# A change to a kernel

A Trainium2 kernel in raw Bass. Each change is traced through the code before it is run; then its result is given, and at the end why.

## The inputs

From the reference program:

~~~python
D_MODEL = 1024
BATCH = 1
SEQ = 1024
DEPTH = 1
HEAD_DIM = 64
N_Q_HEADS = D_MODEL // HEAD_DIM
N_KV_HEADS = 2
GQA_GROUP = N_Q_HEADS // N_KV_HEADS
WINDOW = 128
ATTN_WIDTH = N_Q_HEADS * HEAD_DIM
KV_WIDTH = N_KV_HEADS * HEAD_DIM
N_BUCKETS = 32
MAX_DISTANCE = 128
SGU_WIDTH = D_MODEL
SGU_GROUPS = 8
SGU_GROUP_DIM = SGU_WIDTH // SGU_GROUPS
CHUNK = 128
N_BRANCHES = 2
EPS = 1e-6
NEG_INF = -1e30
SPLITS = (ATTN_WIDTH, KV_WIDTH, KV_WIDTH, ATTN_WIDTH, SGU_WIDTH, SGU_WIDTH, SGU_WIDTH, D_MODEL, D_MODEL)
IN_COLS = 2 * ATTN_WIDTH + 2 * KV_WIDTH + 3 * SGU_WIDTH + N_BRANCHES * D_MODEL
kernel_name = "hybrid_swa_sink_gmlp_gated_block"
_drawn_inputs = setup_inputs
def setup_inputs(seed: int = 0) -> dict:
    key = jax.random.key(seed)
    ks = jax.random.split(key, 16)
    f32 = jnp.float32
    nrm = lambda k, shape, s: jax.random.normal(k, shape, f32) * s
    return {
        "x": nrm(ks[0], (BATCH, SEQ, D_MODEL), 1.0),
        "rel_bias": nrm(ks[1], (N_BUCKETS, N_Q_HEADS), 0.5),
        "pre_norm": 1.0 + nrm(ks[2], (DEPTH, D_MODEL), 0.05),
        "post_norm": 1.0 + nrm(ks[3], (DEPTH, D_MODEL), 0.05),
        "w_in": nrm(ks[4], (DEPTH, D_MODEL, IN_COLS), D_MODEL ** -0.5),
        "sinks": nrm(ks[5], (DEPTH, N_Q_HEADS), 0.5),
        "sgu_ln_g": 1.0 + nrm(ks[6], (DEPTH, SGU_WIDTH), 0.05),
        "sgu_ln_b": nrm(ks[7], (DEPTH, SGU_WIDTH), 0.02),
        "w_spatial": nrm(ks[8], (DEPTH, SGU_GROUPS, CHUNK, CHUNK), CHUNK ** -0.5),
        "b_spatial": 1.0 + nrm(ks[9], (DEPTH, SGU_GROUPS, CHUNK), 0.1),
        "w_branch_a": nrm(ks[10], (DEPTH, ATTN_WIDTH, D_MODEL), ATTN_WIDTH ** -0.5),
        "w_branch_b": nrm(ks[11], (DEPTH, SGU_WIDTH, D_MODEL), SGU_WIDTH ** -0.5),
        "w_out": nrm(ks[12], (DEPTH, D_MODEL, D_MODEL), D_MODEL ** -0.5),
    }
def setup_inputs(seed=0):
    import zlib
    import numpy as np
    out = dict(_drawn_inputs(seed))
    spreads = {}
    factors = {'sinks': 8.0, 'sgu_ln_g': 2.929, 'sgu_ln_b': 7.314}
    for name, (base, spread) in spreads.items():
        noise = np.random.default_rng([zlib.crc32(name.encode()), seed]).standard_normal(out[name].shape)
        drawn = base * np.exp(spread * noise) if base else spread * noise
        out[name] = __import__('jax').numpy.asarray(drawn.astype(out[name].dtype))
    for name, factor in factors.items():
        out[name] = (out[name] * factor).astype(out[name].dtype)
    return out
~~~

## The kernel

This version passes the check below. Parts that the changes do not touch are left out, as marked.

~~~python
import numpy as np
import concourse.bass as bass
from concourse import mybir
from contextlib import ExitStack
P = 128
D_MODEL = 1024
SEQ = 1024
HEAD_DIM = 64
N_HEADS = D_MODEL // HEAD_DIM
N_KV = 2
KT = D_MODEL // P
NT = SEQ // P
# ... lines 13 to 26 left out
V_COL = K_COL + N_KV * HEAD_DIM
GA_COL = V_COL + N_KV * HEAD_DIM
# ... lines 29 to 82 left out
def build(nc, x, rel_bias, pre_norm, post_norm, w_in, sinks, sgu_ln_g, sgu_ln_b,
# ... lines 84 to 99 left out
    tb_d = nc.dram_tensor("tb_d", [KT, P, SEQ], f32)
    ga_d = nc.dram_tensor("ga_d", [KT, P, SEQ], f32)
    gb_d = nc.dram_tensor("gb_d", [KT, P, SEQ], f32)
    v_d = nc.dram_tensor("v_d", [P, 2 * NT * P], i32)
    bias_d = nc.dram_tensor("bias_d", [N_HEADS, BIAS_ROW], f32)
    skew_d = nc.dram_tensor("skew_d", [N_HEADS, P, BIAS_ROW], f32)
    with ExitStack() as ctx:
        def sb(name, shape, dt=f32, scope=ctx):
            return scope.enter_context(nc.sbuf_tensor(name, shape, dt))
        def sem(name):
            return ctx.enter_context(nc.semaphore(name))
        ident = sb("ident", [P, P])
        before = sb("before", [P, P])
        neg_half = sb("neg_half", [P, 1])
        ssq = sb("ssq", [P, 2])
        msq = sb("msq", [P, 2])
        rstd = sb("rstd", [P, 2])
        ssq_o = sb("ssq_o", [P, 2 * NT])
        msq_o = sb("msq_o", [P, NT])
        rstd_o = sb("rstd_o", [P, NT])
        bn6 = sb("bn6", [P, 12])
        mean_var = sb("mean_var", [P, 2])
        var_eps = sb("var_eps", [P, 1])
        ln_rstd = sb("ln_rstd", [P, 1])
        g_col = sb("g_col", [P, KT])
        b_col = sb("b_col", [P, KT])
        sink_b = sb("sink_b", [P, N_HEADS])
        neg_max = sb("neg_max", [P, NT])
        row_sum = sb("row_sum", [P, NT])
        inv_den = sb("inv_den", [P, NT])
        with ExitStack() as s_pairs:
            mv = sb("mv", [P, 7 * 2 * OPW], f32r, s_pairs)
            w_hi = sb("w_hi", [P, 7 * HALF], f32r, s_pairs)
            w_lo = sb("w_lo", [P, 7 * HALF], f32r, s_pairs)
            raw = [sb(f"raw{i}", [P, 1024], f32, s_pairs) for i in range(3)]
            sums = sb("sums", [P, 4 * HALF], f32, s_pairs)
            ev = sb("ev", [P, 4 * HALF], f32, s_pairs)
            c12 = sb("c12", [P, HALF], f32, s_pairs)
            c22 = sb("c22", [P, HALF], f32, s_pairs)
            with ExitStack() as s0:
                b12 = sb("b12", [P, 2 * OPW], f32r, s0)
                ws_st = sb("ws_st", [P, KT * 2 * P], f32r, s0)
                x_both = sb("x_both", [P, 2 * D_MODEL], f32, s0)
                mix_b = [sb(f"mix_b{b}", [P, KT * P], f32, s0) for b in range(2)]
                pre_b = sb("pre_b", [P, D_MODEL], f32, s0)
                wsp = sb("wsp", [P, KT * P], f32, s0)
            with ExitStack() as s1:
                prob = [sb(f"prob{b}", [P, 2 * SINK_W], f32, s1) for b in range(3)]
                o_tmp = [sb(f"o_tmp{b}", [P, 256], f32, s1) for b in range(2)]
                gate = [sb(f"gate{b}", [P, SEQ], f32, s1) for b in range(2)]
                v_st = sb("v_st", [P, 2 * NT * P], f32r, s1)
                with ExitStack() as lands:
                    v_tmp = sb("v_tmp", [P, 2 * NT * P], f32r, lands)
                pt_pack = [sb(f"pt_pack{b}", [P, 512], f32r, s1) for b in range(2)]
                pt_prev = [sb(f"pt_prev{b}", [P, 512], f32r, s1) for b in range(2)]
                neg_s = sb("neg_s", [P, 4 * SINK_W], f32, s1)
                bias_t = sb("bias_t", [P, 512], f32, s1)
                k_hi = sb("k_hi", [P, SEQ], f32r, s1)
                k_lo = sb("k_lo", [P, SEQ], f32r, s1)
                q_st = [sb(f"q_st{h}", [P, SEQ], f32r, s1) for h in range(2)]
            with ExitStack() as s2:
                right0 = sb("right0", [P, 2 * OPW], f32r, s2)
                g_a = sb("g_a", [P, 2 * OPW], f32, s2)
                ub = sb("ub", [P, 4096], f32, s2)
        with ExitStack() as s3:
            right1 = sb("right1", [P, 2 * OPW], f32r, s3)
            w_a = sb("w_a", [P, 2 * OPW], f32, s3)
            left = [sb(f"left{b}", [P, 2 * OPW], f32r, s3) for b in range(2)]
            w_b = sb("w_b", [P, 2 * OPW], f32, s3)
            acc_a = sb("acc_a", [P, 2 * OPW], f32, s3)
            acc_b = sb("acc_b", [P, 2 * OPW], f32, s3)
            p1 = sb("p1", [P, OPW], f32, s3)
            p7 = sb("p7", [P, OPW], f32, s3)
            p74 = sb("p74", [P, OPW], f32, s3)
            t3 = sb("t3", [P, OPW], f32, s3)
            s3_buf = sb("s3_buf", [P, OPW], f32, s3)
            tb = [sb(f"tb{b}", [P, OPW], f32, s3) for b in range(2)]
            post_b = sb("post_b", [P, D_MODEL], f32, s3)
            sb("below_g_b", [P, 4 * OPW], f32, s3)
            g_b = sb("g_b", [P, 2 * OPW], f32, s3)
# ... lines 180 to 186 stand in the diff
        bank_d = (*ps_a, ps_b, ps_c)
        right = (right0, right1)
        x_in = [sem(f"x_in{b}") for b in range(2)]
        pre_in, bs_in, wsp_in = sem("pre_in"), sem("bs_in"), sem("wsp_in")
        small_in, bias_out, skew_out = sem("small_in"), sem("bias_out"), sem("skew_out")
        made = sem("made")
        ssq_ok, msq_ok, rstd_ok, h_ok, tr_done = sem("ssq_ok"), sem("msq_ok"), sem("rstd_ok"), sem("h_ok"), sem("tr_done")
        hs_hi, hs_lo, hc_ok = sem("hs_hi"), sem("hs_lo"), sem("hc_ok")
        hc_out = [sem(f"hc_out{b}") for b in range(2)]
        vb_in = [sem(f"vb_in{b}") for b in range(4)]
        vb_hi_ok, vb_lo_ok = sem("vb_hi_ok"), sem("vb_lo_ok")
        unit_done = sem("unit_done")
        gelu_ok = [sem(f"gelu_ok{b}") for b in range(2)]
        wsh_ok, wsl_ok, rw_done, bmat_ok, bmat_out = (
            sem("wsh_ok"), sem("wsl_ok"), sem("rw_done"), sem("bmat_ok"), sem("bmat_out"))
        var_ok, lnr_ok, vn_ok, vnh_ok, vnl_ok = sem("var_ok"), sem("lnr_ok"), sem("vn_ok"), sem("vnh_ok"), sem("vnl_ok")
        mix_done, mix_lo_out, mix_ok = sem("mix_done"), sem("mix_lo_out"), sem("mix_ok")
        mix_out = [sem(f"mix_out{b}") for b in range(2)]
        raw_in = [sem(f"raw_in{i}") for i in range(3)]
        kvh_ok, kvl_ok, k_done, v_done = sem("kvh_ok"), sem("kvl_ok"), sem("k_done"), sem("v_done")
        khi_ok, klo_ok, k_out, k_in = sem("khi_ok"), sem("klo_ok"), sem("k_out"), sem("k_in")
        vf_ok, vt_done, vs_ok, vd_ok, vhi_ok, vlo_ok, v_out, v_in = (
            sem("vf_ok"), sem("vt_done"), sem("vs_ok"), sem("vd_ok"), sem("vhi_ok"), sem("vlo_ok"), sem("v_out"), sem("v_in"))
        h_in = [sem(f"h_in{b}") for b in range(2)]
        t_ok, thi_ok, tlo_ok = sem("t_ok"), sem("thi_ok"), sem("tlo_ok")
        prod = sem("prod")
        sum_ok, whi_ok, wlo_ok = sem("sum_ok"), sem("whi_ok"), sem("wlo_ok")
        ev_ok, c11_ok, c22_ok, c21_ok = sem("ev_ok"), sem("c11_ok"), sem("c22_ok"), sem("c21_ok")
        qh_ok, ql_ok = sem("qh_ok"), sem("ql_ok")
        gt_ok, gate_ok = sem("gt_ok"), sem("gate_ok")
        bias_in = sem("bias_in")
        sink_ok = sem("sink_ok")
        scores_ok, scores_used, exp_ok, inv_ok, prob_ok = (
            sem("scores_ok"), sem("scores_used"), sem("exp_ok"), sem("inv_ok"), sem("prob_ok"))
        pt_done, ptl_ok, pt_ok, values_ok = sem("pt_done"), sem("ptl_ok"), sem("pt_ok"), sem("values_ok")
        otmp_ok, oadd_ok, og_ok = sem("otmp_ok"), sem("oadd_ok"), sem("og_ok")
        ga_out = [sem(f"ga_out{h}") for h in range(2)]
        mt_ok = sem("mt_ok")
        mt_e1, mt_e2 = [sem(f"mt_e1_{b}") for b in range(2)], [sem(f"mt_e2_{b}") for b in range(2)]
        mt_c12, mt_c22 = sem("mt_c12"), sem("mt_c22")
        mix_in, bmat_in = [sem(f"mix_in{b}") for b in range(2)], sem("bmat_in")
        mm_ok, gu_ok, um_ok, tg_ok, uprod_ok = sem("mm_ok"), sem("gu_ok"), sem("um_ok"), sem("tg_ok"), sem("uprod_ok")
        gb_out = [sem(f"gb_out{b}") for b in range(2)]
        sq = sem("sq")
        a_in = {q: sem(f"a_in{q}") for q in (11, 12, 21, 22)}
        g_in = {q: sem(f"g_in{q}") for q in (11, 12, 21, 22)}
        ta_in = {q: sem(f"ta_in{q}") for q in (11, 12, 21, 22)}
        tb_in = {q: sem(f"tb_in{q}") for q in (11, 12, 21, 22)}
        lh_ok, ll_pool, ll_dve, rh_ok, rl_ok, s_sum, t_sum = (
            sem("lh_ok"), sem("ll_pool"), sem("ll_dve"), sem("rh_ok"), sem("rl_ok"), sem("s_sum"), sem("t_sum"))
        p1_ok, p7_ok, p74_ok, c_ok, gated_ok = sem("p1_ok"), sem("p7_ok"), sem("p74_ok"), sem("c_ok"), sem("gated_ok")
        post_in, xr_in, osq_ok, oms_ok, ors_ok, ow_ok, os_ok, op_ok, oy_ok, y_out = (
            sem("post_in"), sem("xr_in"), sem("osq_ok"), sem("oms_ok"), sem("ors_ok"), sem("ow_ok"), sem("os_ok"),
            sem("op_ok"), sem("oy_ok"), sem("y_out"))
        dve_own, pool_own = sem("dve_own"), sem("pool_own")
        block = ctx.enter_context(nc.Block())
        def slot(i):
            return mv[:, bass.ds(i * 2 * OPW, 2 * OPW)]
        def h_part(k, t):
            if k < 4:
                return slot(0) if t < 4 else b12[:, :]
            return slot(1) if t < 4 else slot(6)
        def vb_hi_tile(k):
            return mv[:, bass.ds(2 * 2 * OPW + k * 1024, 1024)]
        def vb_lo_tile(k):
            return mv[:, bass.ds(2 * 2 * OPW + 8192 + k * 1024, 1024)]
        e1 = (ev[:, 0:HALF], ev[:, HALF:2 * HALF])
        e2 = (ev[:, 2 * HALF:3 * HALF], ev[:, 3 * HALF:4 * HALF])
        v_buf = (ev[:, 0:1024], ev[:, 1024:2048])
        junk = c12[:, :].bitcast(bf16)
        hc = (sums[:, 0:1024], sums[:, 1024:2048])
        land = (raw[0][:, :], raw[1][:, :], raw[2][:, :], ev[:, 1024:2048])
        VN = 5 * HALF
        vn_hi, vn_lo = w_hi[:, VN:VN + 1024], w_lo[:, VN:VN + 1024]
        k_w, v_w = slice(0, 1024), slice(1024, 2048)
        ws4 = ws_st[:, :].rearrange("p (g x t) -> p g x t", g=KT, x=2)
        x_b = (x_both[:, 0:D_MODEL], x_both[:, D_MODEL:2 * D_MODEL])
        h_buf = (pre_b[:, :], wsp[:, :], raw[2][:, :], raw[0][:, :], raw[1][:, :], pre_b[:, :], wsp[:, :], raw[0][:, :])
        t_tmp = (sums[:, :], x_both[:, :])
        k_tmp = (q_st[0], q_st[1])
        bias_row, rel_t = c22[0:N_HEADS, 0:BIAS_ROW], c22[0:N_HEADS, BIAS_ROW:BIAS_ROW + N_BUCKETS]
        ones = b12[:, 0:P]
        S1h, S2h = slice(0, HALF), slice(HALF, 2 * HALF)
        def head(blk, h):
            return slice(blk % 4 * 2 + h, blk % 4 * 2 + h + 1)
# ... lines 272 to 324 left out
        def _(sp):
# ... lines 326 to 429 left out
            def rows(t, cols):
                return out[0, bass.ds(t * P, P), cols]
            def load_bias(p):
                if p == 0:
                    sp.wait_ge(skew_out, 16)
                else:
                    sp.wait_ge(scores_used, 8 * p)
# ... lines 437 to 447 left out
            def load_k(kv):
                rows_kv = slice(kv * HEAD_DIM, (kv + 1) * HEAD_DIM)
                for x, dst in enumerate((k_hi, k_lo)):
                    for h in range(2):
                        sp.dma_start(dst[h * HEAD_DIM:(h + 1) * HEAD_DIM, :].bitcast(i32), k_d[x, rows_kv, :]).then_inc(k_in, 16)
# ... lines 453 to 509 left out
            def y_store(r, h):
                sp.dma_start(rows(r, slice(h * HALF, (h + 1) * HALF)), x_r[r][:, h * HALF:(h + 1) * HALF]).then_inc(y_out, 16)
# ... lines 512 to 612 left out
        def _(pe):
            def vb_mms(t, first, last):
                b = t % 2
                for m in range(first, last):
# ... lines 617 to 619 left out
                    ins = nc.tensor.matmul(acc[b][:, hf * HALF:(hf + 1) * HALF], left, right, start=(m < 2), stop=(m >= 46),
                                           skip_group_check=True)
                return ins
            def transpose_h(t):
                pe.wait_ge(h_ok, t + 1)
                for k in range(KT):
                    ins = nc.tensor.transpose(ps_t[:, k * P:(k + 1) * P], x_b[t % 2][:, k * P:(k + 1) * P], ident[:, :])
                ins.then_inc(tr_done, 1)
            def mix(t):
# ... lines 629 to 635 left out
                for g in range(KT):
                    c = slice(g * P, (g + 1) * P)
                    o = (ps_m, ps_t)[g // 4][:, g % 4 * 2 * P:(g % 4 + 1) * 2 * P]
                    nc.tensor.matmul(o, vn_hi[:, c], ws_st[:, g * 2 * P:(g + 1) * 2 * P], start=True, stop=False,
                                     skip_group_check=True)
                    ins = nc.tensor.matmul(o[:, 0:P], vn_lo[:, c], ws_st[:, g * 2 * P:g * 2 * P + P], start=False, stop=True,
                                           skip_group_check=True)
# ... lines 643 to 658 left out
                vb_mms(t, 12, 26)
                if t < NT - 1:
                    pe.wait_ge(mix_ok, t - 1)
                    pe.wait_ge(hc_ok, t + 1)
                    transpose_h(t + 1)
                vb_mms(t, 26, 48).then_inc(unit_done, 1)
            def vb_tile(t, k, first=0, last=3):
                for part in range(first, last):
                    if k == 0 and part < 2:
                        pe.wait_ge((hs_hi, hs_lo)[part], t + 1)
                    if part == 0:
                        pe.wait_ge(vb_hi_ok, k + 1)
                    if part == 2:
                        wait_vb_lo(pe, k)
                    ins = vb_mms(t, 6 * k + 2 * part, 6 * k + 2 * part + 2)
                return ins
            def kv_mms(b, cols, first, last):
                for m in range(first, last):
                    k, x, hf = m // 6, (m % 6) // 2, m % 2
                    w = slice(cols.start + k * P, cols.start + (k + 1) * P)
                    right = h_part(k, 4 * hf)[:, bass.ds((OPW if x == 1 else 0) + (k % 4) * HALF, HALF)]
                    ins = nc.tensor.matmul(acc[b][:, hf * HALF:(hf + 1) * HALF], (w_lo if x == 2 else w_hi)[:, w], right,
                                           start=(m < 2), stop=(m >= 46), skip_group_check=True)
                return ins
            def wait_c12_read(n):
                if kind(n) == "M":
                    pe.wait_ge(mt_ok, 4 * (n // 2) + 3)
                if kind(n) == "Q":
                    pe.wait_ge(ql_ok, 2 * (n // 2) + 2)
                if kind(n) == "U":
                    pe.wait_ge(gu_ok, 2 * (n - FIRST_U) + 2)
            def wait_c11_read(n):
                if kind(n) == "M":
                    pe.wait_ge(mt_ok, 4 * (n // 2) + 1)
                if kind(n) == "Q":
                    pe.wait_ge(ql_ok, 2 * (n // 2) + 1)
                if kind(n) == "U":
                    pe.wait_ge(gu_ok, 2 * (n - FIRST_U) + 1)
            def product_waits(n, x):
                pe.wait_ge(whi_ok, SPLIT[n, x])
                if n == 0 and x == 6:
                    pe.wait_ge(tlo_ok, 4)
                if x == 1:
                    if n >= 2:
                        wait_c12_read(n - 2)
                    elif n == 0:
                        pe.wait_ge(khi_ok, 1)
                        pe.wait_ge(klo_ok, 1)
                if x == 2:
                    if n:
                        wait_c11_read(n - 1)
                    else:
                        pe.wait_ge(vf_ok, 1)
                if x == 6:
                    pe.wait_ge(ev_ok, 3 * n + 1)
                if x == 7 and n:
                    pe.wait_ge(c21_ok, n)
                if x == 5:
                    pe.wait_ge(ev_ok, 3 * n + 2)
                if x == 3:
                    pe.wait_ge(ev_ok, 3 * n + 3)
                if x == 4:
                    pe.wait_ge(c22_ok, n + 1)
            def product_mms(n, x, first, last):
                bank = {1: ps_a[n % 2], 6: ps_a[n % 2], 5: ps_a[n % 2], 3: ps_a[n % 2], 2: ps_b, 7: ps_c, 4: ps_c}[x]
                right = slot(RIGHT[x])
                left = LEFT[x] * HALF
                for m in range(first, last):
                    y, k = m // 4, m % 4
                    if m == 8:
                        pe.wait_ge(wlo_ok, SPLIT[n, x])
                    ins = nc.tensor.matmul(bank, (w_lo if y == 2 else w_hi)[:, left + k * P:left + (k + 1) * P],
                                           right[:, (OPW if y == 1 else 0) + k * HALF:(OPW if y == 1 else 0) + (k + 1) * HALF],
                                           start=(m == 0 and x in (1, 2, 7)), stop=(m == 11), skip_group_check=True)
                return ins
            def scores(p, blk):
                s = 8 * p + blk
                if blk in (0, 4):
                    pe.wait_ge(ql_ok, 2 * p + (1 if blk == 0 else 2))
                if p in (0, HEAD_PAIRS // 2) and blk == 0:
# ... lines 739 to 750 stand in the diff
                pe.wait_ge(prob_ok, s + 1)
                if s:
                    pe.wait_ge(ptl_ok, s)
                for h in range(2):
                    ins = nc.tensor.transpose(ps_p[:, h * P:(h + 1) * P], prob[blk % 3][:, h * SINK_W:h * SINK_W + P],
                                              ident[:, :])
                ins.then_inc(pt_done, 1)
            def values(p, blk):
                pe.wait_ge(pt_ok, 8 * p + blk + 1)
                if p == 0 and blk == 0:
                    pe.wait_ge(vlo_ok, 2)
                if p == HEAD_PAIRS // 2 and blk == 0:
                    pe.wait_ge(v_in, 16)
                g = 4 * p + blk // 2
                if blk % 2 == 0 and g >= 2:
                    pe.wait_ge(oadd_ok, g - 1)
                o = ps_m[:, (blk // 2 % 2) * 512:(blk // 2 % 2 + 1) * 512].rearrange(
                    "p (h c) -> p h c", h=2)[:, :, (blk % 2) * P:(blk % 2 + 1) * P]
                kbs = (0,) if blk == 0 else (0, 1)
                for kb in kbs:
                    v0 = (kb * NT + blk) * P
                    pt = (pt_pack, pt_prev)[kb]
                    for y in range(2):
                        ins = nc.tensor.matmul(o, v_st[:, v0:v0 + P], pt[blk % 2][:, y * 256:(y + 1) * 256].rearrange("p (h c) -> p h c", h=2),
                                               start=(kb == 0 and y == 0), stop=(kb == kbs[-1] and y == 1), skip_group_check=True)
                ins.then_inc(values_ok, 1)
# ... lines 777 to 786 stand in the diff
                    product_mms(n, x, 0, 6)
                    attend(*at)
                    product_mms(n, x, 6, 12).then_inc(prod, 1)
                else:
                    product_mms(n, x, 0, 12).then_inc(prod, 1)
            pe.wait_ge(made, MADE_IDENT)
            for _ in range(WARM_UP):
                nc.tensor.transpose(acc[0][:, 0:P], ident[:, :], ident[:, :])
            transpose_h(0)
            for _ in range(WARM_UP // 2):
                nc.tensor.transpose(acc[1][:, 0:P], ident[:, :], ident[:, :])
            vb_tile(0, 0)
            vb_tile(0, 1, 0, 2)
            pe.wait_ge(hc_ok, 1)
            transpose_h(1)
            vb_tile(0, 1, 2, 3)
            vb_tile(0, 2)
            for k in range(3):
                vb_tile(1, k)
            vb_tile(0, 3)
            vb_tile(1, 3)
            pe.wait_ge(made, MADE_WSP)
            for g in range(KT):
                c = slice(g * P, (g + 1) * P)
                ins = nc.tensor.transpose(ps_m[:, c], wsp[:, c], ident[:, :])
            ins.then_inc(tr_done, 1)
            vb_tile(0, 4)
            vb_tile(1, 4)
            for k in range(5, 8):
                ins = vb_tile(0, k)
            ins.then_inc(unit_done, 1)
            pe.wait_ge(hc_ok, 2)
            pe.wait_ge(hs_lo, 2)
            transpose_h(2)
            vb_tile(1, 5)
            pe.wait_ge(wsl_ok, 1)
            pe.wait_ge(made, MADE_ONES)
            for q in range(2):
                for y in range(2):
                    ins = nc.tensor.matmul(ps_m[:, q * HALF:(q + 1) * HALF].rearrange("p (g t) -> p g t", g=4), ones,
                                           ws4[:, 4 * q:4 * q + 4, y, :], start=(y == 0), stop=(y == 1), skip_group_check=True)
            ins.then_inc(rw_done, 1)
            vb_tile(1, 6)
            vb_tile(1, 7).then_inc(unit_done, 1)
            for t in range(2, NT):
                vb_unit(t)
            pe.wait_ge(kvl_ok, 1)
            pe.wait_ge(gelu_ok[0], NT // 2)
            kv_mms(0, k_w, 0, 12)
            mix(NT - 2)
            kv_mms(0, k_w, 12, 48).then_inc(k_done, 1)
            pe.wait_ge(kvl_ok, 2)
            pe.wait_ge(gelu_ok[1], NT // 2)
            kv_mms(1, v_w, 0, 12)
            mix(NT - 1)
            kv_mms(1, v_w, 12, 48).then_inc(v_done, 1)
            product(0, 1)
            product(0, 2)
            pe.wait_ge(mix_ok, NT)
            for t in range(NT):
                ins = nc.tensor.transpose(ps_m[:, t * P:(t + 1) * P], gate[0][:, t * P:(t + 1) * P], ident[:, :])
            ins.then_inc(vt_done, 1)
            for s in range(1, 7):
                product(0 if STEPS[s] != 1 else 1, STEPS[s])
            for n in range(1, PAIRS):
                for s in range(7):
                    x = STEPS[s]
                    if x != 1:
                        product(n, x, attention_at(n, s))
                    elif n + 1 < PAIRS:
                        product(n + 1, 1, attention_at(n, s))
            def square_unit(st, x, i):
                f = phase(st, x)
                if i == 0:
                    pe.wait_ge(lh_ok, f + 1)
                    pe.wait_ge(rh_ok, f + 1)
                if x == 1 and st:
                    pe.wait_ge(gated_ok, 16 * (st - 1) + 12 + i + 1)
                if x == 1 and not st and i == 0:
                    pe.wait_ge(oadd_ok, 4 * HEAD_PAIRS)
                    pe.wait_ge(scores_used, 8 * HEAD_PAIRS)
                    pe.wait_ge(ptl_ok, 8 * HEAD_PAIRS)
# ... lines 869 to 885 left out
                for m in range(12):
# ... lines 887 to 892 left out
                    ins = nc.tensor.matmul(bank, l[:, c:c + P], r[:, (OPW if y == 1 else 0) + k * HALF:(OPW if y == 1 else 0) + (k + 1) * HALF],
                                           start=(m == 0 and x in (1, 2, 7)), stop=(m == 11), skip_group_check=True)
# ... lines 895 to 900 left out
        def _(act):
# ... lines 902 to 909 left out
            def h_hi(t):
                act.wait_ge(tr_done, t + (1 if t < 2 else 2))
                for half in range(2):
                    ins = nc.scalar.activation(h_dst(0, half, t), k3(ps_t[:, :])[:, 4 * half:4 * half + 4, :], ACT.Copy)
# ... lines 914 to 916 left out
            def h_copy(t):
# ... lines 918 to 921 left out
                nc.scalar.activation(hc[t % 2], ps_t[:, :], ACT.Copy).then_inc(hc_ok, 1)
# ... lines 923 to 925 left out
            def mix_copy(t):
# ... lines 927 to 929 left out
                for q, ps in enumerate((ps_m, ps_t)):
# ... lines 931 to 1046 left out
            def q_hi(n, half):
                p = n // 2
                cols = slice(half * HALF, (half + 1) * HALF)
# ... lines 1050 to 1059 left out
                nc.scalar.activation(q_st[0][0:64, cols], src[0:64, :], ACT.Copy)
                nc.scalar.activation(q_st[1][64:128, cols], src[64:128, :], ACT.Copy).then_inc(qh_ok, 1)
# ... lines 1062 to 1169 left out
            def exps(p, blk):
                s = 8 * p + blk
                act.wait_ge(scores_used, s + 1)
# ... lines 1173 to 1303 left out
        def _(pool):
# ... lines 1305 to 1333 left out
            for t in range(2, NT):
# ... lines 1335 to 1337 left out
                if t == 2:
                    pool.wait_ge(small_in, 64)
                    nc.gpsimd.memset(bias_row, NEG_INF / HEAD_DIM ** -0.5).then_inc(pool_own, 1)
                    nc.gpsimd.tensor_scalar(sink_b[:, :], sink_b[:, :], -1.0, 1.0, ALU.mult, ALU.mult).then_inc(pool_own, 1)
                    pool.wait_ge(pool_own, 5)
                if t < 6:
                    for bucket, d0, d1 in bucket_runs()[(t - 2) * 8:(t - 1) * 8]:
                        ins = nc.gpsimd.tensor_scalar(
                            bias_row[:, 0:2 * P].rearrange("p (c s) -> p c s", c=2)[:, :, P - d1:P - d0],
                            rel_t[:, bucket:bucket + 1][:, None, :].to_broadcast([N_HEADS, 2, d1 - d0]),
                            1.0 / HEAD_DIM ** -0.5, 1.0, ALU.mult, ALU.mult)
# ... lines 1349 to 1362 left out
            def left_lo(n, first):
# ... lines 1364 to 1366 left out
                c, src = {1: (slice(0, 1024), first_raw(n)[:, :]), 6: (slice(1024, 2048), sums[:, 0:1024]),
                          5: (slice(2048, 3072), sums[:, 1024:2048]), 4: (slice(3072, 3584), second_raw(n)[:, HALF:1024])}[first]
                nc.gpsimd.tensor_tensor(w_lo[:, c], src, w_hi[:, c].bitcast(f32), ALU.subtract).then_inc(wlo_ok, 1)
            def left_lo_square(f):
                pool.wait_ge(lh_ok, f + 1)
                for h in range(2):
                    c = slice(h * OPW // 2, (h + 1) * OPW // 2)
# ... lines 1374 to 1387 left out
            def attend(p, k):
# ... lines 1389 to 1397 left out
                if 3 <= k < 11:
                    blk = k - 3
                    pool.wait_ge(ptl_ok, 8 * p + blk + 1)
# ... lines 1401 to 1406 left out
                if k in (8, 10, 12, 13):
# ... lines 1408 to 1410 left out
                    cols = slice(g * 256, (g + 1) * 256)
# ... lines 1412 to 1464 left out
        def _(dve):
# ... lines 1466 to 1474 left out
            def h_lo(t):
# ... lines 1476 to 1478 left out
                for half in range(2):
                    ins = nc.vector.tensor_tensor(h_dst(1, half, t), k3(ps_t[:, :])[:, 4 * half:4 * half + 4, :],
                                                  h_dst(0, half, t).bitcast(f32), ALU.subtract)
                ins.then_inc(hs_lo, 1)
            def mix_read(t):
                dve.wait_ge(mix_lo_out, t + 1)
                for q, ps in enumerate((ps_m, ps_t)):
# ... lines 1486 to 1502 left out
            def row_weights():
# ... lines 1504 to 1506 left out
                for g in range(KT):
                    c = slice(g * P, (g + 1) * P)
# ... lines 1509 to 1565 left out
            def q_lo(n, half):
                cols = slice(half * HALF, (half + 1) * HALF)
                src = ps_b if half == 0 else ps_a[n % 2]
                dve.wait_ge(qh_ok, 2 * (n // 2) + half + 1)
                own.link(nc.vector.tensor_tensor(q_st[0][64:128, cols], src[0:64, :], q_st[0][0:64, cols].bitcast(f32), ALU.subtract))
                ins = nc.vector.tensor_tensor(q_st[1][0:64, cols], src[64:128, :], q_st[1][64:128, cols].bitcast(f32), ALU.subtract)
# ... lines 1572 to 1585 left out
            def attend(p, k):
# ... lines 1587 to 1590 left out
                if 1 <= k < 9:
                    m2 = slice((k - 1) % 4 * 2, (k - 1) % 4 * 2 + 2)
                    dve.wait_ge(exp_ok, 8 * p + k)
                    nc.vector.reciprocal(inv_den[:, m2], row_sum[:, m2]).then_inc(inv_ok, 1)
                if 3 <= k < 11:
# ... lines 1596 to 1602 left out
                    own.link(nc.vector.tensor_copy(pack[:, 0:256], ps_p))
                    nc.vector.tensor_tensor(pack[:, 256:512], ps_p, pack[:, 0:256].bitcast(f32), ALU.subtract).then_inc(ptl_ok, 1)
                if k < 8:
# ... lines 1606 to 1608 left out
                    if k > 0:
                        own.link(nc.vector.copy_predicated(blocks(ps_s)[:, :, 1, :], before_i, blocks(ps_s)[:, :, 0, :]))
                    for h in range(2):
                        bias = h * 256 + (0 if k else P)
                        ins = nc.vector.tensor_tensor_reduce(
                            out=neg_w(k, h)[:, 0:P], in0=ps_s[:, h * 256 + P:(h + 1) * 256], in1=bias_t[:, bias:bias + P],
                            scale=-HEAD_DIM ** -0.5, scalar=sink_b[:, 2 * p + h:2 * p + h + 1], op0=ALU.add, op1=ALU.min,
                            accum_out=neg_max[:, head(k, h)])
                    ins.then_inc(scores_used, 1)
# ... lines 1618 to 1733 left out
            def out_weigh(q, i):
# ... lines 1735 to 1739 left out
                cols = slice(0, HALF) if q in (11, 21) else slice(HALF, 2 * HALF)
# ... lines 1741 to 1989 left out
~~~

## The check

Each version is built for the chip and then run in the instruction-level simulator with its race detector on. The run must end, and the outputs must be finite and agree with the reference within bounds. A version can fail by a data race, a semaphore race, a deadlock, NaN or inf, wrong values, a read of memory that it has not written, or a refusal by the build. The simulator fills memory that was never written with NaN and refuses most reads of bytes that still belong to an earlier tile.

## Change 1, to the kernel above

~~~diff
--- before.py
+++ after.py
@@ -180,7 +180,7 @@
         acc = [ctx.enter_context(nc.psum_tensor(f"acc{b}", [P, 1024], f32)) for b in range(2)]
         ps_t = ctx.enter_context(nc.psum_tensor("ps_t", [P, 1024], f32))
         ps_m = ctx.enter_context(nc.psum_tensor("ps_m", [P, 1024], f32))
-        ps_s, ps_p = ps_t[:, 0:512], ps_t[:, 512:768]
+        ps_s, ps_p = ps_t[:, 256:768], ps_t[:, 768:1024]
         ps_a = (acc[0][:, 0:HALF], acc[0][:, HALF:1024])
         ps_b, ps_c = acc[1][:, 0:HALF], acc[1][:, HALF:1024]
         bank_a = (ps_t[:, 0:HALF], ps_t[:, HALF:1024], ps_m[:, 0:HALF], ps_m[:, HALF:1024])
@@ -739,12 +739,16 @@
                     pe.wait_ge(k_in, 64 * (1 if p == 0 else 2))
                 if s:
                     pe.wait_ge(scores_used, s)
+                    pe.wait_ge(ptl_ok, max(s - 3, 8 * p))
                 lo = P if blk == 0 else 0
                 kc = (blk - 1) * P
                 for h in range(2):
-                    for kbuf, a in ((k_hi, True), (k_lo, False)):
-                        ins = nc.tensor.matmul(ps_s[:, h * 256 + lo:(h + 1) * 256], q_st[h][:, blk * P:(blk + 1) * P],
-                                               kbuf[:, kc + lo:kc + 256], start=a, stop=not a, skip_group_check=True)
+                    nc.tensor.matmul(ps_s[:, h * 256 + lo:(h + 1) * 256], q_st[h][:, blk * P:(blk + 1) * P],
+                                     k_hi[:, kc + lo:kc + 256], start=True, stop=False, skip_group_check=True)
+                for h in range(2):
+                    rows = slice(h * HEAD_DIM, (h + 1) * HEAD_DIM)
+                    ins = nc.tensor.matmul(ps_s[:, h * 256 + lo:(h + 1) * 256], q_st[h][rows, blk * P:(blk + 1) * P],
+                                           k_lo[rows, kc + lo:kc + 256], start=False, stop=True, skip_group_check=True)
                 ins.then_inc(scores_ok, 1)
             def transpose_p(p, blk):
                 s = 8 * p + blk
@@ -777,10 +781,10 @@
             def attend(p, k):
                 if 5 <= k < 13:
                     values(p, k - 5)
+                if k < 8:
+                    scores(p, k)
                 if 3 <= k < 11:
                     transpose_p(p, k - 3)
-                if k < 8:
-                    scores(p, k)
             def product(n, x, at=None):
                 product_waits(n, x)
                 if at:
~~~

### Trace

1. The hunks in order:
- `ps_s` moves from `ps_t[:, 0:512]` to `256:768`, and `ps_p` from `512:768` to `768:1024`. `ps_t` covers two 2 KiB banks, split at column 512.
- `scores` gains `pe.wait_ge(ptl_ok, max(s - 3, 8 * p))`.
- The score matmuls become h0 hi, h1 hi, h0 lo, h1 lo. Each lo one contracts 64 rows.
- PE `attend` issues `scores(p, k)` before `transpose_p(p, k - 3)`.

2. Does any matmul cross a bank? h=0 writes columns 256:512 in bank 0; h=1 writes 512:768 in bank 1. For blk 0, `lo = P` gives 384:512 and 640:768. Each output stays in one bank.

3. Does a start flag destroy an open group? The Trainium skill's PSUM page says that `first_mm` clears bits over the bank and written quadrants. The h0 start clears bank 0 and the h1 start bank 1, so both groups may be open together. `transpose_p` writes bank 1 only after both lo matmuls have been issued, and matmuls complete in order. Both groups are finished by then.

4. Are the half contractions right? `q_hi` writes `q_st[0][0:64]` and `q_st[1][64:128]`; `q_lo` writes the opposite halves. `rows` selects 0:64 for h=0 and 64:128 for h=1, so the high part of q in both cases. `load_k` fills both halves of `k_lo`. The one dropped term is q_lo·k_lo, a product of two residuals and far below the rest. Operand start partitions are 0 and 64, matching on both sides. The two different row tiles write different banks, so the row-tile collision does not arise.

5. PE scores against the DVE read of `ps_p` in bank 1: before `scores(p, k)`, the last transpose issued is blk k-4, whose completed read gives `ptl_ok` 8p+k-3 = s-3. At k=3 that is 8p; at k=7 it is 8p+4. For k=0 to 2 the maximum gives 8p, all reads of the previous pair. These values close that direction.

6. PE transpose against the DVE read of `ps_s` h=1 in bank 1: at k=3, `scores` waits `scores_used` 8p+3, so the blk 2 read is over. Then `transpose_p(0)` runs while scores 3 are already announced. DVE `attend` copies `ps_p` before its `if k < 8` score block, so it consumes transpose k-3 first and reads scores k later. The pt_done wait is in lines left out, but that copy needs it. The same holds at k=5 and k=7.

7. What happens at k=8, where no `scores` call supplies a `scores_used` wait? `transpose_p(5)` waits `prob_ok` 8p+6 and `ptl_ok` 8p+5. DVE gives that `ptl_ok` at k=7, before it reads scores 7 and raises `scores_used` to 8p+8. Neither wait alone proves the read over. `values(p, 3)` waits `pt_ok` 8p+4, which does not prove it either. Two possible closers remain: the writer of `prob_ok`, if it comes after `exps(p, 7)` with its `act.wait_ge(scores_used, s + 1)`, and the product waits (`ev_ok`, `whi_ok`) that precede attend 8. Their producers' order is left out. This place stays open on the printed lines.

8. At k=9, `ptl_ok` 8p+6 comes from DVE step 8, after the blk 7 read, which orders it. k=10 follows likewise.

9. Can the new order deadlock? scores k needs `scores_used` and `ptl_ok` from DVE step k-1. Transpose k-3 needs its probabilities, and DVE step k then needs that transpose. With the old order DVE also did its copy before scores k, so prob k-3 could not have depended on `scores_used` of block k. No cycle arises; at p=0, k=0 no new wait is issued because `s` is 0.

10. Other users of `ps_t`: `square_unit` waits `scores_used` and `ptl_ok` at `8 * HEAD_PAIRS`, covering both views in both banks. Before attention, PE waits `mix_ok` NT. ACT waits `scores_used` rather than `scores_ok`, so its input is the SBUF copy. `copy_predicated` over `blocks(ps_s)` keeps its 512-column shape.

11. Weighing: numerics, flags and the `ptl_ok` guard all hold. The riskiest access is the bank 1 transpose at k=8 beside the DVE read of scores 7. It is closed only by unseen ordering through the exponentials or the product evictions, both of which run in lockstep with attention. The swap in `attend` and the exact s-3 count cover every printed trip below 8. A pass is somewhat more likely, with a bank race at k=8 as the alternative.

Verdict before the run: it passes the check (chance of passing: 57 in 100).

### Result

The version failed with a data race.

~~~text
PsumBankConflict: PSUM bank conflict (core 0): PE WRITE(ps_t) and the earlier DVE WRITE(ps_t) both use PSUM bank 5, partitions 0-31, and nothing orders them: the earlier instruction is DVE instruction #200 and engine PE is only synchronized with DVE instructions through #199.
Prior Instruction I-9012 : DVE CopyPredicated wait:S[exp_ok]>=6 out=[dt.float32@ps_t_set+384:[[1024, 128], [256, 2], [1, 128]]] in=[dt.int32@before_set:[[128, 128], [0, 2], [1, 128]], dt.float32@ps_t_set+256:[[1024, 128], [256, 2], [1, 128]]]  update:S[dve_own]++1
Current Instruction I-1736 :  PE Matmult wait:S[ptl_ok]>=5 out=[dt.float32@ps_t_set+768:[[1024, 128], [1, 128]]] in=[dt.float32@ident_set:[[128, 128], [1, 128]], dt.float32@prob2_set:[[258, 128], [1, 128]]] start_tensor_calc=True stop_tensor_calc=True is_transpose=True tile_size=(128, 128) tile_position=(0, 0) 
~~~

## Trying a fix

Step 7's open place: the PE write at `ps_t` 768, waiting `ptl_ok` 5, is `transpose_p(0, 5)`; DVE #200 is `copy_predicated`, whose second run starts at 640, also bank 5. Sync ends at #199. The transpose needs `scores_used` 8p+8.

~~~diff
--- before.py
+++ after.py
@@ -754,4 +754,6 @@
                 s = 8 * p + blk
                 pe.wait_ge(prob_ok, s + 1)
+                if blk == 5:
+                    pe.wait_ge(scores_used, 8 * p + 8)
                 if s:
                     pe.wait_ge(ptl_ok, s)
~~~

The last reduction of block 7 raises `scores_used` to 8p+8, after `copy_predicated`, so transpose 5 follows every score access. Earlier transposes inherit the wait of `scores(p, k)`; later ones follow through PE order. DVE reaches this count in the same `attend` call that supplies `ptl_ok` 8p+5, needing only scores 7, already issued, and exponentials, so a cycle is unlikely. The remaining risk is a left-out user of bank 1 or the half-row matmuls. Chance of passing: 87 in 100.

The patched version passed the check.

The pass confirms that the `scores_used` wait at block 5 closes the reported race, and the patched version was not run on a chip. It cures the fault and keeps all hunks. It gives up the overlap of transpose 5, and of the PE work queued behind it, with DVE's work on scores 7; for the transpose the shared bank forbids that overlap. The printed lines show no other place to mend. The forecast's "needing only scores 7" and exponentials rests partly on left-out lines. The forecast's "Earlier transposes inherit the wait of `scores(p, k)`" covers only the blocks before k: against DVE's work on scores k, transpose k-3 is ordered by DVE's earlier copy of `ps_p`, whose wait for the transpose is in lines left out. No run tested the reordered or half-row matmuls alone.

## Why change 1 failed

The deciding rule is from the Trainium skill's PSUM page: two engines must not use one bank and quadrant at once, even at different addresses. It states that such overlaps raise `PSUM_COLLISION` and can corrupt or drop data, so a chip would be harmed whenever the two accesses coincide; that was not run. Before the change, `ps_s` (0:512) and `ps_p` (512:768) lay in different banks, so the transposes needed no order against the score accesses.

The trace in hindsight. Step 7 found the exact place and rightly showed that neither wait it checked covers it. It then offered the `prob_ok` writer and the product waits as possible closers, and step 11 turned that possibility into "closed only by unseen ordering" and a pass.

Nothing printed supported this. `transpose_p(p, 5)` needs probabilities of block 5 only, which do not by their data depend on scores 7. The last `scores_used` wait printed for PE in the pair asks for 8p+7, one short of what the patched version waits for. The move of `ps_s`, whose h=1 half now lies in the bank of `ps_p`, created a new need for order, and no hunk added a wait to `transpose_p`.

Step 7 also named only a read, although `copy_predicated` writes `ps_s` as well. Steps 5, 6 and 8 recount correctly.

To carry over. When two PSUM views come to share a bank and quadrant, check both directions of every pair of engines, including the drain iterations where the call that carried the wait (here `scores` for k < 8) no longer runs. Where no printed line closes such a pair, count it as open: left-out lines may order it, but that possibility is no proof.
